# A change to a kernel

A Trainium2 kernel in Tile. Each change is traced through the code before it is run; then its result is given, and at the end why.

## The inputs

From the reference program:

~~~python
D_MODEL = 1024
BATCH = 1
SEQ = 256
DEPTH = 2
N_EVEN = (DEPTH + 1) // 2
N_ODD = DEPTH // 2
N_SUB = 3
D_FF = 2816
EPS = 1e-6
POOL_WINDOWS = (2, 4, 8, 16)
POOL_GROUPS = len(POOL_WINDOWS)
POOL_WIDTH = D_MODEL // 2
POOL_GROUP_DIM = POOL_WIDTH // POOL_GROUPS
DIFF_HEADS = 4
DIFF_HEAD_DIM = 64
DIFF_V_DIM = 2 * DIFF_HEAD_DIM
DIFF_QK_WIDTH = DIFF_HEADS * 2 * DIFF_HEAD_DIM
DIFF_WIDTH = DIFF_HEADS * DIFF_V_DIM
Q_BLOCK = 128
EVEN_IN = POOL_WIDTH + 2 * DIFF_QK_WIDTH + DIFF_WIDTH
EVEN_MIX = POOL_WIDTH + DIFF_WIDTH
MLSTM_HEADS = 4
MLSTM_QK_DIM = 128
MLSTM_V_DIM = 256
MLSTM_CHUNK = 128
MLSTM_QK_WIDTH = MLSTM_HEADS * MLSTM_QK_DIM
MLSTM_V_WIDTH = MLSTM_HEADS * MLSTM_V_DIM
ODD_IN = 2 * MLSTM_QK_WIDTH + 2 * MLSTM_V_WIDTH + 2 * MLSTM_HEADS
ODD_MIX = MLSTM_V_WIDTH
kernel_name = "hybrid_pool_diffattn_mlstm_macaron_adaln"
~~~

The reference program's inputs, by name, type and shape:

~~~text
x: float32 [1, 256, 1024]
c: float32 [1, 1024]
w_mod: float32 [2, 1024, 9216]
b_mod: float32 [2, 9216]
norm_g: float32 [2, 3, 1024]
w_ffn_gate: float32 [2, 2, 1024, 2816]
w_ffn_up: float32 [2, 2, 1024, 2816]
w_ffn_down: float32 [2, 2, 2816, 1024]
w_in_even: float32 [1, 1024, 2048]
w_pool: float32 [1, 4, 128, 128]
pool_scale: float32 [1, 512]
diff_lambda: float32 [1, 4, 64]
diff_subln_g: float32 [1, 128]
w_out_even: float32 [1, 1024, 1024]
w_in_odd: float32 [1, 1024, 3080]
b_gates_odd: float32 [1, 2, 4]
mlstm_norm_g: float32 [1, 1024]
w_out_odd: float32 [1, 1024, 1024]
final_g: float32 [1024]
~~~

## The kernel

This version passes the check below.

~~~python
from contextlib import ExitStack
import concourse.bass as bass
import concourse.tile as tile
from concourse import mybir
from concourse.masks import make_identity
from concourse._compat import with_exitstack
F32 = mybir.dt.float32
F32R = mybir.dt.float32r
AF = mybir.ActivationFunctionType
ALU = mybir.AluOpType
AX = mybir.AxisListType
P = 128
D = 1024
T = 256
KT = D // P
FF = 2816
NF = FF // P
DEPTH = 2
NSUB = 3
EPS = 1e-6
NEG = -1.0e30
CHUNK_UNITS = 16
HALF_UNITS = 8
WINDOWS = (2, 4, 8, 16)
LAMBDA_INIT = 0.2
NH = 4
XC = T + 2
def _blocks(text):
    return [(v[0], int(v[1])) for v in text.split()]
EVEN_IN_ORDER = _blocks("q0 k0 v0 q1 k1 v1 q2 k2 v2 q3 k3 v3 u3 u2 u1 u0")
EVEN_OFF = {"u": 0, "q": 4, "k": 8, "v": 12}
EVEN_OUT_K = (4, 5, 6, 3, 2, 7, 1, 0)
ODD_IN_ORDER = _blocks("k0 q0 v0 v1 k1 q1 v2 v3 k2 q2 v4 v5 k3 q3 v6 v7 o0 o1 o2 o3 o4 o5 o6 o7")
ODD_OFF = {"q": 0, "k": 4, "v": 8, "o": 16}
NSTART = 8
NEARLY = 4
CONST_BASE = 16512
RAW_PHASE, HIGH_PHASE, LOW_PHASE = 128, 448, 192
SKIP = 192
START_BLOCKS = [(f, i) for f in range(NSTART) for i in range(2)]
PACK, PACK2 = {}, {}
def _lay(d, items):
    o = 0
    for n, w in items:
        d[n] = (o, o + w)
        o += w
    return o
NPACK = _lay(PACK, (("norm_g", 48), ("final_g", 8), ("b_mod", 144), ("pool_scale", 4), ("subln_g", 1),
                    ("mlstm_g", 8), ("b_gates", 1)))
NPACK2 = _lay(PACK2, (("w_gates", 64), ("w_pool", 512), ("lam", 256)))
def sweep(blocks, ks, group=2, late=1):
    blocks, ks = list(blocks), list(ks)
    for b in blocks[:group]:
        for k in ks[:-late]:
            yield b, k
    for k in ks[-late:]:
        for b in blocks[:group]:
            yield b, k
    for b in blocks[group:]:
        for k in ks:
            yield b, k
def ffn_blocks():
    return [(f, i) for f in range(NF) for i in range(2)]
def ffn_sweep(first):
    if not first:
        yield from sweep(ffn_blocks(), range(KT))
        return
    for k in range(KT):
        for b in START_BLOCKS:
            yield b, k
    for b in ffn_blocks()[len(START_BLOCKS):]:
        for k in range(KT):
            yield b, k
def weight_units():
    units = []
    for l in range(DEPTH):
        for s in range(2):
            units += [((("gate", "up")[i], l, s), k, f) for (f, i), k in ffn_sweep(l == 0 and s == 0)]
            units += [(("down", l, s), f, n) for n, f in sweep(range(KT), range(NF))]
            if s == 1:
                continue
            if l % 2 == 0:
                units += [(("in_even", l // 2), k, EVEN_OFF[a] + i) for (a, i), k in sweep(EVEN_IN_ORDER, range(KT))]
                units += [(("out_even", l // 2), k, n) for n, k in sweep(range(KT), EVEN_OUT_K, 3, 2)]
            else:
                units += [(("in_odd", l // 2), k, ODD_OFF[a] + i) for (a, i), k in sweep(ODD_IN_ORDER, range(KT))]
                units += [(("out_odd", l // 2), k, n) for n, k in sweep(range(KT), range(KT), 4, 2)]
    return units
def mod_order():
    out = []
    for g in range(0, DEPTH * NSUB * 3, 3):
        norm = [(g + w) * KT + k for k in range(KT) for w in range(2)]
        out += norm
        if g:
            out[-2 * KT:-2 * KT] = [(g - 1) * KT + k for k in range(KT)]
    return out + [(DEPTH * NSUB * 3 - 1) * KT + k for k in range(KT)]
MOD_POINTS = ((8, 8), (41, 32), (72, 44), (104, 56), (124, 68), (145, 72))
def mod_schedule(nchunks):
    out = []
    for j in range(nchunks):
        v = 8.0 if j <= MOD_POINTS[0][0] else 72.0
        for (a, va), (b, vb) in zip(MOD_POINTS, MOD_POINTS[1:]):
            if a < j <= b:
                v = va + (vb - va) * (j - a) / (b - a)
        out.append(int(v + 1e-9))
    return out
@with_exitstack
def trunk_kernel(ctx: ExitStack, tc: tile.TileContext, xT, crow, pack, pack2, wst, mst, outT):
    nc = tc.nc
    nchunks = wst.shape[0]
    const = ctx.enter_context(tc.tile_pool(name="const", bufs=1))
    raw_pool = ctx.enter_context(tc.tile_pool(name="raw", bufs=5))
    wh_pool = ctx.enter_context(tc.tile_pool(name="wh", bufs=4))
    wl_pool = ctx.enter_context(tc.tile_pool(name="wl", bufs=4))
    tmp = ctx.enter_context(tc.tile_pool(name="tmp", bufs=2))
    small = ctx.enter_context(tc.tile_pool(name="small", bufs=2))
    skip = ctx.enter_context(tc.tile_pool(name="skip", bufs=1))
    hids = [ctx.enter_context(tc.tile_pool(name="hid0", bufs=23))]
    skip2 = ctx.enter_context(tc.tile_pool(name="skip2", bufs=1))
    hids.append(ctx.enter_context(tc.tile_pool(name="hid1", bufs=23)))
    ps_one = ctx.enter_context(tc.tile_pool(name="ps_one", bufs=8, space=bass.MemoryType.PSUM))
    uid = [0]
    def nm(s):
        uid[0] += 1
        return f"{s}_{uid[0]}"
    def one():
        return ps_one.tile([P, 512], F32, tag="one", name=nm("one"))
    turn = [0]
    def slot(dt=F32, i=None):
        if i is None:
            i = turn[0] = 1 - turn[0]
        return hids[i].tile([P, T], dt, tag="hid", name=nm("hid"))
    def slots():
        return slot(F32R, 0), slot(F32R, 1)
    def scol(n, w=1, bufs=None):
        kw = {} if bufs is None else {"bufs": bufs}
        return small.tile([P, w], F32, tag=n, name=nm(n), **kw)
    at = [CONST_BASE]
    def fixed(name, w, dt=F32, shape=None):
        at[0] += -(-w * 4 // 32) * 32
        return const.tile(shape or [P, w], dt, name=name)
    def fill(pool, w, name):
        if w:
            pool.tile([P, w // 4], F32, name=name)
    def up_to(phase, mod):
        w = (phase - at[0]) % mod
        at[0] += w
        fill(const, w, nm("fill"))
    modc, xh, xl = [], [], []
    for i in range(2 * KT):
        if i % 2 == 0:
            up_to(RAW_PHASE, 256)
        if i == KT:
            up_to(RAW_PHASE + 256, 512)
        (xh if i < KT else xl).append(fixed(f"x{i}", XC, F32R))
        if i % 2 == 1 and len(modc) < DEPTH * NSUB * 3:
            modc += [fixed(f"mod{len(modc) + j}", KT) for j in range(6)]
    mhalf = fixed("mhalf", 2)
    wgh = fixed("wgh", 64, F32R)
    up_to(HIGH_PHASE, 512)
    xs = [[fixed(f"xs{k}", T, F32R)] for k in range(KT)]
    wgl = fixed("wgl", 64, F32R)
    up_to(LOW_PHASE, 512)
    for k in range(KT):
        xs[k].append(fixed(f"xs{k}l", T, F32R))
    pk = fixed("pk", NPACK)
    pk2 = fixed("pk2", NPACK2)
    cact = fixed("cact", D)
    xa = fixed("xa", KT * T, shape=[P, KT, T])
    x = [xa[:, k, :] for k in range(KT)]
    rext = fixed("rext", XC)
    ident = fixed("ident", P)
    ones = fixed("ones", P)
    gc, hg = fixed("gc", 1), fixed("hg", KT)
    ghalf = fixed("ghalf", DEPTH * NSUB * 3 * KT)
    mask2 = fixed("mask2", P, F32R)
    identr = fixed("identr", P, F32R)
    maskT = fixed("maskT", P)
    tri = fixed("tri", P)
    band = fixed("band", len(WINDOWS) * 3 * P, shape=[P, len(WINDOWS), 3 * P])
    up_to(0, 512)
    fill(skip, SKIP, "skip")
    fill(skip2, (LOW_PHASE - HIGH_PHASE) % 512, "skip2")
    def pcol(n, i=0, w=1):
        if n in PACK:
            return pk[:, PACK[n][0] + i:PACK[n][0] + i + w]
        return pk2[:, PACK2[n][0] + i:PACK2[n][0] + i + w]
    cr = raw_pool.tile([P, 2048], F32, tag="raw", name="cr")[0:1, 0:D]
    nc.scalar.dma_start(cr, crow)
    nc.scalar.dma_start(pk, pack)
    for k in range(0, KT, 4):
        nc.sync.dma_start(xa[:, k:k + 4, :], xT[:, k:k + 4, :])
    nc.vector.memset(ones, 1.0)
    onesr = xs[KT - 1][1]
    nc.vector.tensor_copy(onesr, ones[:, 0:1].broadcast_to([P, T]))
    junk = scol("junk", 1)
    nc.scalar.activation(junk, ones[:, 0:1], AF.Silu)
    warm = one()
    def warm_up(n):
        for _ in range(n):
            tc.keep_in_program_order(nc.tensor.matmul(warm[:, 0:T], lhsT=onesr[:, 0:P], rhs=onesr, start=True,
                                                         stop=True))
    for i in range(2):
        ps = one()
        nc.tensor.matmul(ps, lhsT=ones[0:1, :], rhs=cr[:, i * 512:(i + 1) * 512], start=True, stop=True)
        nc.scalar.activation(cact[:, i * 512:(i + 1) * 512], ps, AF.Silu)
    nc.vector.memset(mhalf, -0.5)
    nc.vector.memset(rext[:, T:XC], 1.0)
    make_identity(nc, ident)
    def constants():
        m3 = tmp.tile([P, 2, 3 * P], F32, tag="sc", name="m3")[:, 0, 0:P]
        g = nc.gpsimd
        def band_mask(w, lo, n, b):
            m = band[:, b, lo:lo + n]
            yield lambda: g.affine_select(out=m, in_=m, pattern=[[1, n]], compare_op=ALU.is_ge, fill=0.0,
                                          base=0, channel_multiplier=-1)
            yield lambda: g.affine_select(out=m, in_=m, pattern=[[-1, n]], compare_op=ALU.is_ge, fill=0.0,
                                          base=w - 1, channel_multiplier=1)
            yield lambda: g.tensor_tensor(out=m[:, 0:P], in0=m[:, 0:P], in1=ident, op=ALU.subtract)
        yield lambda: g.memset(m3, 0.0)
        yield lambda: g.affine_select(out=m3, in_=m3, pattern=[[-1, P]], compare_op=ALU.is_ge, fill=NEG, base=0,
                                      channel_multiplier=1)
        yield lambda: g.tensor_copy(mask2, m3)
        yield lambda: g.tensor_copy(identr, ident)
        yield lambda: g.memset(maskT, 0.0)
        yield lambda: g.affine_select(out=maskT, in_=maskT, pattern=[[1, P]], compare_op=ALU.is_ge,
                                      fill=NEG, base=0, channel_multiplier=-1)
        yield lambda: g.memset(tri, 1.0)
        yield lambda: g.affine_select(out=tri, in_=tri, pattern=[[1, P]], compare_op=ALU.is_ge,
                                      fill=0.0, base=0, channel_multiplier=-1)
        for b, w in enumerate(WINDOWS):
            yield lambda: g.memset(band[:, b, :], 1.0 / w)
            for t in range(w - 1):
                yield lambda: g.memset(band[:, b, t:t + 1], 1.0 / (t + 1))
            for lo, n in ((0, T), (T, P)):
                yield from band_mask(w, lo, n, b)
    def constants_lane(behind):
        for i, piece in enumerate(constants()):
            with tc.issue_after(behind):
                piece()
            if i % 2:
                yield 4
        nc.sync.dma_start(pk2, pack2)
        yield 64
        nc.gpsimd.tensor_copy(wgh, pcol("w_gates", 0, 64))
        nc.gpsimd.tensor_tensor(out=wgl, in0=pcol("w_gates", 0, 64), in1=wgh.bitcast(F32), op=ALU.subtract)
    mod_sched = mod_schedule(nchunks)
    mods = mod_order()
    mod_done = [0]
    mod_wait = []
    def mod_chunk(parts=1):
        m = mod_done[0]
        mod_done[0] += 1
        r = raw_pool.tile([P, 2048], F32, tag="raw", name=nm("rawm"))
        w = 2048 // parts
        for i in range(parts):
            nc.sync.dma_start(r[:, i * w:(i + 1) * w], mst[m][:, i * w:(i + 1) * w])
        mod_wait.append((m, r))
    def mod_column(n):
        g = n // KT
        if g % 3 == 2 and (g // 3) % NSUB != 1:
            return 0.5, ghalf[:, n:n + 1]
        return 1.0, pcol("b_mod", n)
    def mod_sums(keep, sums=None):
        while len(mod_wait) > keep:
            m, r = mod_wait[0]
            if sums is None:
                mod_wait.pop(0)
            for i in range(2) if sums is None else range(sums):
                n = mods[2 * m + i]
                if n in mod_ready:
                    continue
                ri = r[:, i * D:(i + 1) * D]
                factor, first = mod_column(n)
                nc.vector.tensor_tensor_reduce(
                    out=ri, in0=ri, in1=cact, scale=factor, scalar=first,
                    op0=ALU.mult, op1=ALU.add, accum_out=modc[n // KT][:, n % KT:n % KT + 1])
                mod_ready[n] = True
            if sums is not None:
                return
    mod_ready = {}
    def mod_step(fresh):
        if mod_wait and mods[2 * mod_wait[0][0]] in mod_ready:
            mod_sums(len(mod_wait) - 1)
        elif mod_wait and fresh:
            mod_sums(0, 1)
    whs, wls, raws = {}, {}, {}
    loaded, split_done, unit_next = [0], [0], [0]
    look = [2]
    def load_half(i):
        c, sl = i // 2, slice((i % 2) * 1024, (i % 2 + 1) * 1024)
        if i % 2 == 0:
            raws[c] = raw_pool.tile([P, 2048], F32, tag="raw", name=nm("raww"))
            loaded[0] = c + 1
        nc.sync.dma_start(raws[c][:, sl], wst[c][:, sl])
    def high(i):
        whs[i] = wh_pool.tile([P, 1024], F32R, tag="wh", name=nm("wh"))
        nc.scalar.activation(whs[i], raws[i // 2][:, (i % 2) * 1024:(i % 2 + 1) * 1024], AF.Copy)
    def split_to(h):
        while split_done[0] <= min(h, 2 * nchunks - 1):
            i = split_done[0]
            split_done[0] += 1
            c = i // 2
            if loaded[0] <= c:
                while mod_done[0] < mod_sched[c]:
                    mod_chunk()
                raws[c] = raw_pool.tile([P, 2048], F32, tag="raw", name=nm("raww"))
                nc.sync.dma_start(raws[c], wst[c])
                loaded[0] = c + 1
            src = raws[c][:, (i % 2) * 1024:(i % 2 + 1) * 1024]
            if i not in whs:
                high(i)
            wls[i] = wl_pool.tile([P, 1024], F32R, tag="wl", name=nm("wl"))
            ins = nc.vector.tensor_tensor(out=wls[i], in0=src, in1=whs[i].bitcast(F32), op=ALU.subtract)
            with tc.issue_after(ins.ins):
                mod_step(i % 2 == 1)
    lanes = []
    def step(lane):
        try:
            lane[1] = unit_next[0] + next(lane[0])
        except StopIteration:
            lanes.remove(lane)
    def spawn(gen):
        lanes.append([gen, unit_next[0]])
        step(lanes[-1])
    def tick():
        for lane in list(lanes):
            if lane in lanes and lane[1] <= unit_next[0]:
                step(lane)
    def run_until(cond):
        while not cond():
            assert lanes
            for lane in list(lanes):
                if lane in lanes:
                    step(lane)
    def unit():
        u = unit_next[0]
        h = u // HALF_UNITS
        split_to(h + look[0])
        tick()
        unit_next[0] += 1
        sl = slice((u % HALF_UNITS) * P, (u % HALF_UNITS + 1) * P)
        return whs[h][:, sl], wls[h][:, sl]
    def mm3(out, r, start, stop, skip=False):
        wh, wl = unit()
        rh, rl = r
        nc.tensor.matmul(out, lhsT=wh, rhs=rh, start=start, stop=False, skip_group_check=skip)
        nc.tensor.matmul(out, lhsT=wl, rhs=rh, start=False, stop=False, skip_group_check=skip)
        nc.tensor.matmul(out, lhsT=wh, rhs=rl, start=False, stop=stop, skip_group_check=skip)
    def gemm(order, ks, rhs, out, done, early=()):
        ks = list(ks)
        for b, k in order:
            r = (xh[k], xl[k]) if b in early else rhs(k)
            mm3(out(b), r, k == ks[0], k == ks[-1])
            if k == ks[-1]:
                done(b)
    def need_mod(g, k0=0, k1=KT):
        while not all(g * KT + k in mod_ready for k in range(k0, k1)):
            mod_sums(len(mod_wait) - 1)
    A_cols = {}
    def mod_cols(l, s, k):
        if (l, s) not in A_cols:
            A_cols[(l, s)] = scol("acol", KT)
        g = (l * NSUB + s) * 3
        for w in range(2):
            need_mod(g + w, k, k + 1)
        a = A_cols[(l, s)][:, k:k + 1]
        nc.vector.scalar_tensor_tensor(out=a, in0=modc[g + 1][:, k:k + 1], scalar=1.0,
                                       in1=pcol("norm_g", (l * NSUB + s) * KT + k), op0=ALU.add, op1=ALU.mult)
        return a, modc[g][:, k:k + 1]
    stat = {}
    def square(k, eng, alone=False):
        if k == 0:
            stat["acc"], stat["sq"] = tmp.tile([P, XC], F32, tag="acc", name=nm("acc"))[:, 0:T], None
            nc.scalar.activation(stat["acc"], x[k], AF.Square)
            return
        sq = tmp.tile([P, T], F32, tag="sq", name=nm("sq"))
        nc.scalar.activation(sq, x[k], AF.Square)
        if alone:
            stat["sq"] = sq
        else:
            eng.tensor_tensor(out=stat["acc"], in0=stat["acc"], in1=sq, op=ALU.add)
    def prep_x(k, key):
        ak, bk = mod_cols(*key, k)
        bk = bk.broadcast_to([P, 2])
        nc.scalar.activation(xh[k][:, 0:T], x[k], AF.Copy, scale=ak)
        nc.vector.scalar_tensor_tensor(out=xl[k][:, 0:T], in0=x[k], scalar=ak, in1=xh[k][:, 0:T].bitcast(F32),
                                       op0=ALU.mult, op1=ALU.subtract)
        nc.vector.tensor_copy(xh[k][:, T:XC], bk)
        nc.vector.tensor_tensor(out=xl[k][:, T:XC], in0=bk, in1=xh[k][:, T:XC].bitcast(F32), op=ALU.subtract)
    def rstd_cols(ss, n, width, tag):
        v = scol(tag + "v", width)
        nc.vector.tensor_scalar(out=v, in0=ss, scalar1=1.0 / n, scalar2=EPS, op0=ALU.mult, op1=ALU.add)
        r = scol(tag + "r", width)
        nc.gpsimd.tensor_tensor(out=r, in0=v, in1=mhalf[:, 0:width], op=ALU.pow)
        return r
    def stats_sum():
        ps = one()
        for i in range(2):
            sl = slice(i * P, (i + 1) * P)
            parts = [v for v in (stat["acc"], stat["sq"]) if v is not None]
            for j, v in enumerate(parts):
                nc.tensor.matmul(ps[:, i:i + 1], lhsT=v[:, sl], rhs=ones[:, 0:1], start=j == 0,
                                 stop=j == len(parts) - 1)
        r = rstd_cols(ps[:, 0:2], D, 2, "n")
        stat["rcol"] = r
    def stats_bcast():
        ps = one()
        for i in range(2):
            nc.tensor.matmul(ps[:, i * P:(i + 1) * P], lhsT=stat["rcol"][:, i:i + 1].broadcast_to([P, P]), rhs=ident,
                             start=True, stop=True)
        return ps[:, 0:T]
    ready = {"stats": False, "wait": [], "x": -1}
    def stats_lane(wait, key, then=None):
        yield wait
        stats_sum()
        yield 7
        ps = stats_bcast()
        nc.scalar.activation(rext[:, 0:T], ps, AF.Copy)
        ready["stats"] = True
        for f in ready["wait"]:
            f()
        ready["wait"] = []
        if then is not None:
            then()
        shift = modc[(key[0] * NSUB + key[1]) * 3]
        for k in range(KT):
            yield 4
            norm_x(k, rext[:, 0:T], A_cols[key][:, k:k + 1], shift[:, k:k + 1], xs[k])
            ready["x"] = k
    def norm_x(k, r, a, b, to):
        xn = tmp.tile([P, T], F32, tag="sq", name=nm("xn"))
        nc.vector.scalar_tensor_tensor(out=xn, in0=x[k], scalar=a, in1=r, op0=ALU.mult, op1=ALU.mult)
        nc.scalar.activation(to[0], xn, AF.Identity, bias=b)
        nc.vector.scalar_tensor_tensor(out=to[1], in0=xn, scalar=b, in1=to[0].bitcast(F32),
                                       op0=ALU.add, op1=ALU.subtract)
    def normed(k):
        run_until(lambda: ready["x"] >= k)
        return xs[k]
    def after_stats(f):
        if ready["stats"]:
            f()
        else:
            ready["wait"].append(f)
    def residual(l, s, n, ps, nxt):
        nc.vector.scalar_tensor_tensor(out=x[n], in0=ps, scalar=modc[(l * NSUB + s) * 3 + 2][:, n:n + 1], in1=x[n],
                                       op0=ALU.mult, op1=ALU.add)
        if nxt is not None:
            prep_x(n, nxt)
            square(n, nc.gpsimd)
        else:
            square(n, nc.gpsimd, n == KT - 1)
            nc.scalar.activation(fin[:, n, :], x[n], AF.Copy, scale=pcol("final_g", n))
    def to_x(l, s, order, ks, rhs, nxt):
        outs = {}
        def out(n):
            if n not in outs:
                outs[n] = one()
            return outs[n][:, 0:T]
        def done(n):
            if n == 0:
                need_mod((l * NSUB + s) * 3 + 2)
            residual(l, s, n, outs.pop(n)[:, 0:T], nxt)
        gemm(order, ks, rhs, out, done)
    def swiglu(f, hs, gate, bias_g, up, bias_u):
        sg = tmp.tile([P, T], F32, tag="sg", name=nm("sg"))
        nc.scalar.activation(sg, gate, AF.Silu, bias=bias_g)
        h = tmp.tile([P, XC], F32, tag="h", name=nm("h"))[:, 0:T]
        nc.vector.scalar_tensor_tensor(out=h, in0=up, scalar=bias_u, in1=sg, op0=ALU.add, op1=ALU.mult)
        hh, hl = slots()
        nc.scalar.activation(hh[:, 0:T], h, AF.Copy)
        nc.gpsimd.tensor_tensor(out=hl[:, 0:T], in0=h, in1=hh[:, 0:T].bitcast(F32), op=ALU.subtract)
        hs[f] = (hh[:, 0:T], hl[:, 0:T])
    def ffn(l, s, nxt):
        hs, ts = {}, {}
        early = [b for b in ffn_blocks() if b[0] < NEARLY]
        def done(b):
            f, i = b
            if i == 0:
                return
            if b not in early:
                g, u = (ts.pop((f, i))[:, 0:T] for i in range(2))
                swiglu(f, hs, g, 0.0, u, 0.0)
                return
            def evac():
                t = tmp.tile([P, 2, XC], F32, tag="t", name=nm("t"))
                for i in range(2):
                    nc.vector.tensor_tensor(out=t[:, i, :], in0=ts.pop((f, i))[:, 0:XC], in1=rext, op=ALU.mult)
                swiglu(f, hs, t[:, 0, 0:T], t[:, 0, T:T + 1], t[:, 1, 0:T], t[:, 1, T:T + 1])
            after_stats(evac)
        def out(b):
            if b not in ts:
                ts[b] = one()
            return ts[b][:, 0:XC] if b in early else ts[b][:, 0:T]
        ready["stats"], ready["x"] = False, -1
        spawn(stats_lane(15, (l, s)))
        gemm(ffn_sweep(False), range(KT), normed, out, done, early)
        to_x(l, s, sweep(range(KT), range(NF)), range(NF), lambda f: hs[f], nxt)
    def first_ffn(nxt):
        hs, ts, xn = {}, {}, []
        mod_chunk(2)
        for i in range(2):
            load_half(i)
        acc, sq = [slot()[:, 0:T] for _ in range(2)], [slot()[:, 0:T] for _ in range(KT)]
        for k in range(KT):
            to = acc[0] if k == 0 else acc[1] if k == 4 else sq[k]
            if k in (2, 3, 5, 6, 7):
                nc.scalar.activation(to, x[k], AF.Square)
            else:
                nc.vector.tensor_tensor(out=to, in0=x[k], in1=x[k], op=ALU.mult)
            if k % 4:
                last = nc.vector.tensor_tensor(out=acc[k // 4], in0=acc[k // 4], in1=to, op=ALU.add)
                tc.keep_in_program_order(last)
        warm_up(8)
        pss = one()
        for j, v in enumerate(acc):
            for i in range(2):
                tc.keep_in_program_order(
                    nc.tensor.matmul(pss[:, i:i + 1], lhsT=v[:, i * P:(i + 1) * P], rhs=ones[:, 0:1],
                                     start=j == 0 and i == 0, stop=j == 1, skip_group_check=True))
            warm_up((2, 7)[j])
        v = scol("nv", 2)
        with tc.issue_after(last.ins):
            mod_sums(0, 1)
        nv = nc.vector.tensor_scalar(out=v, in0=pss[:, 0:2], scalar1=1.0 / D, scalar2=EPS, op0=ALU.mult, op1=ALU.add)
        tc.keep_in_program_order(nv)
        stat["rcol"] = scol("nr", 2)
        pw = nc.gpsimd.tensor_tensor(out=stat["rcol"], in0=v, in1=mhalf, op=ALU.pow)
        after = nc.vector.tensor_copy(scol("after", 2), stat["rcol"])
        tc.keep_in_program_order(after)
        with tc.issue_after(after.ins):
            mod_sums(0)
        psb = stats_bcast()
        warm_up(4)
        def bank(f):
            if f not in ts:
                ts[f] = one()
            return ts[f]
        def out(b):
            f, i = b
            return bank(f)[:, i * T:(i + 1) * T]
        def done(b):
            f, i = b
            if i == 1:
                t = ts.pop(f)
                swiglu(f, hs, t[:, 0:T], 0.0, t[:, T:2 * T], 0.0)
        order = list(ffn_sweep(True))
        nb = len(START_BLOCKS)
        nh = 2
        look[0] = 0
        for k in range(KT):
            if k:
                mod_chunk()
                mod_sums(0)
            while nh * HALF_UNITS < (k + 1) * nb:
                load_half(nh)
                nh += 1
            a, b = mod_cols(0, 0, k)
            xn.append(slot()[:, 0:T])
            if k == 0:
                for i in range(2):
                    high(i)
            xi = nc.vector.scalar_tensor_tensor(out=xn[k], in0=x[k], scalar=a, in1=psb if k == 0 else rext[:, 0:T],
                                                op0=ALU.mult, op1=ALU.mult)
            xc = nc.scalar.activation(xs[k][0], xn[k], AF.Identity, bias=b)
            if k == 0:
                tc.keep_in_program_order(xc)
                tc.keep_in_program_order(nc.scalar.activation(rext[:, 0:T], psb, AF.Copy))
                with tc.issue_after(xi.ins):
                    split_to(1)
            nc.vector.scalar_tensor_tensor(out=xs[k][1], in0=xn[k], scalar=b, in1=xs[k][0].bitcast(F32),
                                           op0=ALU.add, op1=ALU.subtract)
            split_to(((k + 1) * nb - 1) // HALF_UNITS)
            if k == 0:
                ws = [(out(b), unit(), b) for b, _ in order[0:nb]]
                for j in range(3):
                    for o, (wh, wl), b in ws:
                        tc.keep_in_program_order(
                            nc.tensor.matmul(o, lhsT=wl if j == 1 else wh, rhs=xs[0][j // 2],
                                             start=j == 0 and b[1] == 0, stop=False, skip_group_check=True))
                spawn(constants_lane(pw.ins))
                continue
            for b, _ in order[k * nb:(k + 1) * nb]:
                mm3(out(b), xs[k], False, k == KT - 1, True)
                if k == KT - 1:
                    done(b)
        look[0] = 2
        with tc.issue_after(xi.ins):
            nc.vector.tensor_scalar(out=ghalf, in0=pcol("b_mod", 0, 144), scalar1=0.5, scalar2=None, op0=ALU.mult)
            nc.vector.tensor_scalar(out=gc, in0=pcol("subln_g"), scalar1=1.0 - LAMBDA_INIT, scalar2=None, op0=ALU.mult)
            nc.vector.tensor_scalar(out=hg, in0=pcol("mlstm_g", 0, 8), scalar1=0.5, scalar2=None, op0=ALU.mult)
        gemm(order[KT * nb:], range(KT), lambda k: xs[k], out, done)
        to_x(0, 0, sweep(range(KT), range(NF)), range(NF), lambda f: hs[f], nxt)
    def split_y(src, col):
        yh, yl = slots()
        nc.scalar.activation(yh[:, 0:T], src, AF.Copy, scale=col)
        nc.vector.scalar_tensor_tensor(out=yl[:, 0:T], in0=src, scalar=col, in1=yh[:, 0:T].bitcast(F32),
                                       op0=ALU.mult, op1=ALU.subtract)
        return yh[:, 0:T], yl[:, 0:T]
    def in_proj(key, blocks, then, done):
        outs = {}
        early = blocks[:2 * NEARLY]
        def out(b):
            if b not in outs:
                outs[b] = one()
            return outs[b][:, 0:XC] if b in early else outs[b][:, 0:T]
        def evac(b):
            t = tmp.tile([P, XC], F32, tag="h", name=nm("ti"))
            nc.vector.tensor_tensor(out=t, in0=outs.pop(b)[:, 0:XC], in1=rext, op=ALU.mult)
            done(b, t[:, 0:T], t[:, T:T + 1])
        def landed(b):
            if b in early:
                after_stats(lambda: evac(b))
            else:
                done(b, outs.pop(b)[:, 0:T], 0.0)
        ready["stats"], ready["x"] = False, -1
        spawn(stats_lane(15, key, then))
        gemm(sweep(blocks, range(KT)), range(KT), normed, out, landed, early)
    def keep(src, bias):
        p = slot()
        nc.scalar.activation(p[:, 0:T], src, AF.Identity, bias=bias)
        return p
    def even_mixer(l, nxt):
        lamc = scol("lamc", 4)
        parts, vT, ys = {}, {}, {}
        def scalars():
            for i in range(2):
                la = pcol("lam", 128 * i, 64)
                nc.vector.tensor_tensor_reduce(
                    out=la, in0=la, in1=pcol("lam", 128 * i + 64, 64), scale=1.0, scalar=0.0,
                    op0=ALU.mult, op1=ALU.add, accum_out=lamc[:, i:i + 1])
            nc.scalar.activation(lamc[:, 0:2], lamc[:, 0:2], AF.Exp)
            nc.vector.tensor_tensor(out=lamc[:, 2:3], in0=lamc[:, 1:2], in1=lamc[:, 0:1], op=ALU.subtract)
            nc.vector.tensor_scalar(out=lamc[:, 3:4], in0=lamc[:, 2:3], scalar1=LAMBDA_INIT, scalar2=None,
                                    op0=ALU.subtract)
        def head(h):
            yield 8
            q, kk = parts.pop(("q", h)), parts.pop(("k", h))
            pp = [one(), one()]
            for c in range(2):
                rows = slice(64 * c, 64 * c + 64)
                nc.tensor.matmul(pp[c][:, 0:4 * P].rearrange("p (a b) -> p a b", b=2 * P)[:, :, 0:P], lhsT=identr,
                                 rhs=mask2.rearrange("p (a b) -> p a b", a=1).broadcast_to([P, 2, P]), start=True,
                                 stop=False, skip_group_check=True)
                nc.tensor.matmul(pp[c][:, 0:P], lhsT=q[rows, 0:P], rhs=kk[rows, 0:P], start=False, stop=True,
                                 skip_group_check=True)
                nc.tensor.matmul(pp[c][:, P:3 * P], lhsT=q[rows, P:T], rhs=kk[rows, 0:T], start=False, stop=True,
                                 skip_group_check=True)
            sc = tmp.tile([P, 2, 3 * P], F32, tag="sc", name=nm("sc"))
            cols = (slice(0, P), slice(P, 3 * P))
            mx, nb, sm, r = (small.tile([P, 2, 2], F32, tag=n, name=nm(n)) for n in ("mx", "nb", "sm", "rs"))
            for i in range(2):
                for c in range(2):
                    nc.vector.tensor_reduce(out=mx[:, i, c:c + 1], in_=pp[c][:, cols[i]], axis=AX.X, op=ALU.max)
            nc.vector.tensor_scalar(out=nb, in0=mx, scalar1=-0.125, scalar2=None, op0=ALU.mult)
            for i in range(2):
                for c in range(2):
                    nc.scalar.activation(sc[:, c, cols[i]], pp[c][:, cols[i]], AF.Exp, bias=nb[:, i, c:c + 1],
                                         scale=0.125, accum_out=sm[:, i, c:c + 1])
            nc.vector.reciprocal(r, sm)
            r1 = scol("r1", 2)
            nc.vector.tensor_scalar(out=r1, in0=r[:, :, 1], scalar1=lamc[:, 3:4], scalar2=None, op0=ALU.mult)
            for i in range(2):
                nc.scalar.activation(sc[:, 0, cols[i]], sc[:, 0, cols[i]], AF.Copy, scale=r[:, i, 0:1])
                nc.vector.scalar_tensor_tensor(out=sc[:, 0, cols[i]], in0=sc[:, 1, cols[i]], scalar=r1[:, i:i + 1],
                                               in1=sc[:, 0, cols[i]], op0=ALU.mult, op1=ALU.add)
            yield 28
            pt = one()
            for j in range(3):
                nc.tensor.transpose(out=pt[:, j * P:(j + 1) * P], in_=sc[:, 0, j * P:(j + 1) * P], identity=ident)
            aT = tmp.tile([P, 3 * P], F32, tag="aT", name=nm("aT"), bufs=3)
            nc.scalar.activation(aT, pt[:, 0:3 * P], AF.Copy)
            yield 12
            while h not in vT:
                yield 1
            po = one()
            nc.tensor.matmul(po[:, 0:P], lhsT=aT[:, 0:P], rhs=vT[h][:, 0:P], start=True, stop=True)
            nc.tensor.matmul(po[:, P:T], lhsT=aT[:, P:2 * P], rhs=vT[h][:, 0:P], start=True, stop=False)
            nc.tensor.matmul(po[:, P:T], lhsT=aT[:, 2 * P:3 * P], rhs=vT[h][:, P:T], start=False, stop=True)
            ss = scol("ss", 2)
            oq = slot()
            for i in range(2):
                sl = slice(i * P, (i + 1) * P)
                nc.scalar.activation(oq[:, sl], po[:, sl], AF.Square, accum_out=ss[:, i:i + 1])
            rr = rstd_cols(ss, P, 2, "h")
            for i in range(2):
                sl = slice(i * P, (i + 1) * P)
                nc.scalar.activation(oq[:, sl], po[:, sl], AF.Copy, scale=rr[:, i:i + 1])
            yield 12
            py = one()
            for i in range(2):
                sl = slice(i * P, (i + 1) * P)
                nc.tensor.transpose(out=py[:, sl], in_=oq[:, sl], identity=ident)
            ys[4 + h] = split_y(py[:, 0:T], gc)
        def turn_v(i):
            yield 12
            p = parts.pop(("v", i))
            pt = one()
            for j in range(2):
                nc.tensor.transpose(out=pt[:, j * P:(j + 1) * P], in_=p[:, j * P:(j + 1) * P], identity=ident)
            v = slot()
            nc.scalar.activation(v[:, 0:T], pt[:, 0:T], AF.Copy)
            yield 9
            vT[i] = v
        def pool_group(g, src, bias):
            u = keep(src, bias)
            yield 16
            pz = one()
            for i in range(2):
                sl = slice(i * P, (i + 1) * P)
                nc.tensor.matmul(pz[:, sl], lhsT=u[:, sl], rhs=pcol("w_pool", g * P, P), start=True, stop=True)
            z = slot()
            nc.scalar.activation(z[:, 0:T], pz[:, 0:T], AF.Copy)
            yield 18
            ps = one()
            nc.tensor.matmul(ps[:, 0:P], lhsT=z[:, 0:P], rhs=band[:, g, 0:P], start=True, stop=True)
            nc.tensor.matmul(ps[:, P:T], lhsT=z[:, 0:P], rhs=band[:, g, P:T], start=True, stop=False)
            nc.tensor.matmul(ps[:, P:T], lhsT=z[:, P:T], rhs=band[:, g, T:3 * P], start=False, stop=True)
            ys[g] = split_y(ps[:, 0:T], pcol("pool_scale", g))
        def done(blk, src, bias):
            kind, i = blk
            if kind == "u":
                spawn(pool_group(i, src, bias))
                return
            parts[blk] = keep(src, bias)
            if kind == "v":
                spawn(turn_v(i))
            if kind == "k":
                spawn(head(i))
        def rhs(k):
            run_until(lambda: k in ys)
            return ys[k]
        in_proj((l, 1), EVEN_IN_ORDER, scalars, done)
        to_x(l, 1, sweep(range(KT), EVEN_OUT_K, 3, 2), EVEN_OUT_K, rhs, nxt)
    def odd_mixer(l, nxt):
        st = {"ready": False, "dw": {}, "qw": {}}
        QS = 128.0 ** -0.5
        parts, ST, kTw, qp, hnT, ys = {}, {}, {}, {}, {}, {}
        def new(n):
            return small.tile([P, 2, 4], F32, tag=n, name=nm(n))
        def gates():
            yield 1
            pg = one()
            for k in range(KT):
                sl = slice(8 * k, 8 * k + 8)
                nc.tensor.matmul(pg[0:8, 0:XC], lhsT=wgh[:, sl], rhs=xh[k], start=k == 0, stop=False)
                nc.tensor.matmul(pg[0:8, 0:XC], lhsT=wgh[:, sl], rhs=xl[k], start=False, stop=False)
                nc.tensor.matmul(pg[0:8, 0:XC], lhsT=wgl[:, sl], rhs=xh[k], start=False, stop=k == KT - 1)
            gr = tmp.tile([P, XC], F32, tag="acc", name=nm("gr"))
            gb = small.tile([8, 1], F32, tag="gb", name=nm("gb"))
            nc.vector.tensor_tensor(out=gr[0:8, :], in0=pg[0:8, 0:XC], in1=rext[0:8, :], op=ALU.mult)
            nc.vector.tensor_tensor(out=gb, in0=gr[0:8, T:T + 1], in1=pcol("b_gates")[0:8, :], op=ALU.add)
            nc.scalar.activation(gr[0:8, 0:T], gr[0:8, 0:T], AF.Identity, bias=gb)
            yield 5
            pgt = one()
            for c in range(2):
                nc.tensor.transpose(out=pgt[:, 8 * c:8 * c + 8], in_=gr[0:8, c * P:(c + 1) * P],
                                    identity=ident[0:8, 0:8])
            g = small.tile([P, 2, 8], F32, tag="gt", name=nm("gt"))
            nc.vector.tensor_copy(g.rearrange("p a b -> p (a b)"), pgt[:, 0:16])
            f = g[:, :, 4:8]
            ab, e, u, d, ln, lf = (new(n) for n in ("ab", "e", "u", "d", "ln", "lf"))
            nc.scalar.activation(ab, f, AF.Abs)
            nc.scalar.activation(e, ab, AF.Exp, scale=-1.0)
            nc.vector.tensor_scalar(out=u, in0=e, scalar1=1.0, scalar2=None, op0=ALU.add)
            nc.scalar.activation(ln, u, AF.Ln)
            nc.vector.scalar_tensor_tensor(out=d, in0=u, scalar=-1.0, in1=e, op0=ALU.add, op1=ALU.subtract)
            nc.vector.reciprocal(u, u)
            nc.vector.tensor_tensor(out=d, in0=d, in1=u, op=ALU.mult)
            nc.vector.tensor_tensor(out=ln, in0=ln, in1=d, op=ALU.subtract)
            nc.vector.scalar_tensor_tensor(out=lf, in0=f, scalar=0.0, in1=ln, op0=ALU.min, op1=ALU.subtract)
            yield 24
            pc = one()
            nc.tensor.matmul(pc[:, 0:8], lhsT=tri, rhs=lf.rearrange("p a b -> p (a b)"), start=True, stop=True)
            b, col = new("bb"), new("col")
            nc.vector.tensor_copy(b.rearrange("p a b -> p (a b)"), pc[:, 0:8])
            nc.vector.tensor_tensor(out=col, in0=g[:, :, 0:4], in1=b, op=ALU.subtract)
            yield 5
            pr = one()
            for c in range(2):
                nc.tensor.transpose(out=pr[0:4, c * P:(c + 1) * P], in_=col[:, c, :], identity=ident)
                nc.tensor.transpose(out=pr[0:4, T + c * P:T + (c + 1) * P], in_=b[:, c, :], identity=ident)
            rw = tmp.tile([P, 2, XC], F32, tag="t", name=nm("rw")).rearrange("p a b -> p (a b)")[0:4, 0:512]
            nc.vector.tensor_copy(rw, pr[0:4, :])
            mr = small.tile([4, T], F32, tag="mr", name=nm("mr"), bufs=1)
            mp = small.tile([4, 1], F32, tag="mp", name=nm("mp"))
            zr = small.tile([4, P], F32, tag="zr", name=nm("zr"), bufs=1)
            nc.vector.memset(zr, NEG)
            nc.vector.tensor_tensor_scan(out=mr[:, 0:P], data0=rw[:, 0:P], data1=zr, initial=0.0,
                                         op0=ALU.max, op1=ALU.max)
            nc.vector.tensor_tensor(out=mp, in0=rw[:, T + P - 1:T + P], in1=mr[:, P - 1:P], op=ALU.add)
            nc.vector.tensor_tensor_scan(out=mr[:, P:T], data0=rw[:, P:T], data1=zr, initial=mp,
                                         op0=ALU.max, op1=ALU.max)
            dg = small.tile([4, 2, 4], F32, tag="dg4", name=nm("dg4"))
            nc.vector.tensor_scalar(out=dg[:, 0, :], in0=ident[0:4, 0:4], scalar1=mp, scalar2=None, op0=ALU.mult)
            nc.vector.tensor_scalar(out=dg[:, 1, :], in0=ident[0:4, 0:4], scalar1=mr[:, P - 1:P], scalar2=None,
                                    op0=ALU.mult)
            yield 14
            pm = one()
            nc.tensor.matmul(pm[:, 0:8], lhsT=ones[0:4, :], rhs=dg.rearrange("p a b -> p (a b)"),
                             start=True, stop=True)
            for c in range(2):
                nc.tensor.transpose(out=pm[:, 8 + 4 * c:12 + 4 * c], in_=mr[:, c * P:(c + 1) * P],
                                    identity=ident[0:4, 0:4])
            mc = small.tile([P, 4, 4], F32, tag="mc", name=nm("mc"))
            nc.vector.tensor_copy(mc.rearrange("p a b -> p (a b)"), pm[:, 0:16])
            thr, wc = new("thr"), scol("wc", 4)
            nc.vector.tensor_tensor(out=thr, in0=b, in1=mc[:, 2:4, :], op=ALU.add)
            nc.scalar.activation(thr, thr, AF.Exp, scale=-1.0)
            nc.vector.tensor_tensor(out=wc, in0=col[:, 0, :], in1=mc[:, 1, :], op=ALU.subtract)
            nc.scalar.activation(wc, wc, AF.Exp)
            nc.vector.tensor_scalar(out=wc, in0=wc, scalar1=QS, scalar2=None, op0=ALU.mult)
            for h in range(NH):
                pb4 = one()
                nc.tensor.matmul(pb4[:, 0:T], lhsT=ident[0:4, h:h + 1].broadcast_to([4, P]), rhs=mr,
                                 start=True, stop=True)
                dw, qw = slot(), slot()
                for c in range(2):
                    sl = slice(c * P, (c + 1) * P)
                    nc.vector.tensor_tensor(out=dw[:, sl], in0=maskT, in1=pb4[:, sl], op=ALU.subtract)
                    nc.scalar.activation(dw[:, sl], dw[:, sl], AF.Exp, bias=col[:, c, h:h + 1])
                nc.scalar.activation(qw[:, 0:P], pb4[:, P:T], AF.Exp, bias=mc[:, 0, h:h + 1], scale=-1.0)
                st["dw"][h], st["qw"][h] = dw, qw
                yield 6
            st["thr"], st["wc"], st["ready"] = thr, wc, True
        def head_qk(h):
            yield 10
            while not st["ready"]:
                yield 1
            yield 4 * h
            q, kk = parts.pop(("q", h)), parts.pop(("k", h))
            pq = one()
            ps, pt = pq[:, 0:T], pq[:, T:2 * T]
            for c in range(2):
                sl = slice(c * P, (c + 1) * P)
                nc.tensor.matmul(ps[:, sl], lhsT=kk[:, sl], rhs=q[:, sl], start=True, stop=True)
            s = slot()
            nc.vector.scalar_tensor_tensor(out=s[:, 0:T], in0=ps[:, 0:T], scalar=QS, in1=st["dw"].pop(h)[:, 0:T],
                                           op0=ALU.mult, op1=ALU.mult)
            nc.tensor.transpose(out=pt[:, 0:P], in_=kk[:, 0:P], identity=ident)
            kw, qw = slot(), slot()
            nc.scalar.activation(kw[:, 0:P], pt[:, 0:P], AF.Copy, scale=st["wc"][:, h:h + 1])
            nc.vector.tensor_tensor(out=qw[:, 0:P], in0=q[:, P:T], in1=st["qw"].pop(h)[:, 0:P], op=ALU.mult)
            yield 6
            ST[h], kTw[h], qp[h] = s, kw, qw
        def head_v(h):
            yield 9
            va = tmp.tile([P, 2, XC], F32, tag="t", name=nm("va"))
            pt = one().rearrange("p (a b) -> p a b", a=2)
            for c in range(2):
                for j in range(2):
                    nc.tensor.transpose(out=pt[:, c, j * P:(j + 1) * P],
                                        in_=parts[("v", 2 * h + j)][:, c * P:(c + 1) * P], identity=ident)
            nc.scalar.activation(va[:, :, 0:T], pt[:, :, 0:T], AF.Copy)
            nc.vector.memset(va[:, :, T:T + 1], 1.0)
            yield 6
            while h not in ST:
                yield 1
            NV = T + 1
            pc = one()
            nc.tensor.matmul(pc[:, 0:NV], lhsT=kTw[h][:, 0:P], rhs=va[:, 0, 0:NV], start=True, stop=True)
            cp = tmp.tile([P, XC], F32, tag="acc", name=nm("cp"))
            nc.scalar.activation(cp[:, 0:NV], pc[:, 0:NV], AF.Copy)
            yield 8
            num = [one(), one()]
            nc.tensor.matmul(num[0][:, 0:NV], lhsT=ST[h][:, 0:P], rhs=va[:, 0, 0:NV], start=True, stop=True)
            nc.tensor.matmul(num[1][:, 0:NV], lhsT=ST[h][:, P:T], rhs=va[:, 1, 0:NV], start=True, stop=False)
            nc.tensor.matmul(num[1][:, 0:NV], lhsT=qp[h][:, 0:P], rhs=cp[:, 0:NV], start=False, stop=True)
            r, ss = scol("dr", 2), scol("dss", 2)
            hq = [slot(), slot()]
            for c in range(2):
                nc.scalar.activation(r[:, c:c + 1], num[c][:, T:NV], AF.Abs)
            nc.vector.tensor_tensor(out=r, in0=r, in1=st["thr"][:, :, h], op=ALU.max)
            nc.vector.reciprocal(r, r)
            for c in range(2):
                nc.scalar.activation(hq[c][:, 0:T], num[c][:, 0:T], AF.Square, scale=r[:, c:c + 1],
                                     accum_out=ss[:, c:c + 1])
            rr = rstd_cols(ss, T, 2, "h")
            nc.vector.tensor_tensor(out=rr, in0=rr, in1=r, op=ALU.mult)
            for c in range(2):
                nc.scalar.activation(hq[c][:, 0:T], num[c][:, 0:T], AF.Copy, scale=rr[:, c:c + 1])
            yield 26
            pt = one().rearrange("p (a b) -> p a b", a=2)
            for j in range(2):
                for c in range(2):
                    nc.tensor.transpose(out=pt[:, j, c * P:(c + 1) * P], in_=hq[c][:, j * P:(j + 1) * P],
                                        identity=ident)
            for j in range(2):
                hn = slot()
                nc.scalar.activation(hn[:, 0:T], pt[:, j, 0:T], AF.Copy, scale=hg[:, 2 * h + j:2 * h + j + 1])
                hnT[2 * h + j] = hn
        def done(blk, src, bias):
            kind, i = blk
            if kind == "o":
                th = slot()
                nc.scalar.activation(th[:, 0:T], src, AF.Tanh, scale=0.5)
                spawn(gate_h(i, th))
                return
            parts[blk] = keep(src, bias)
            if kind == "q":
                spawn(head_qk(i))
            if kind == "v" and i % 2 == 1:
                spawn(head_v(i // 2))
        def gate_h(i, th):
            while i not in hnT:
                yield 1
            y = slot()[:, 0:T]
            nc.vector.scalar_tensor_tensor(out=y, in0=th[:, 0:T], scalar=1.0, in1=hnT[i][:, 0:T],
                                           op0=ALU.add, op1=ALU.mult)
            yh, yl = slots()
            nc.scalar.activation(yh[:, 0:T], y, AF.Copy)
            nc.vector.tensor_tensor(out=yl[:, 0:T], in0=y, in1=yh[:, 0:T].bitcast(F32), op=ALU.subtract)
            ys[i] = (yh[:, 0:T], yl[:, 0:T])
        def rhs(k):
            run_until(lambda: k in ys)
            return ys[k]
        in_proj((l, 1), ODD_IN_ORDER, lambda: spawn(gates()), done)
        to_x(l, 1, sweep(range(KT), range(KT), 4, 2), range(KT), rhs, nxt)
    fin = None
    for l in range(DEPTH):
        if l == 0:
            first_ffn((l, 1))
        else:
            ffn(l, 0, (l, 1))
        if l % 2 == 0:
            even_mixer(l, (l, 2))
        else:
            odd_mixer(l, (l, 2))
        last = l + 1 == DEPTH
        if last:
            fin = raw_pool.tile([P, KT, T], F32, tag="raw", name="fin")
        ffn(l, 2, None if last else (l + 1, 0))
    warm = one()
    def warm_end(n):
        for _ in range(n):
            tc.keep_in_program_order(nc.tensor.matmul(warm[:, 0:T], lhsT=xs[0][0][:, 0:P], rhs=xs[1][0], start=True,
                                                      stop=True))
    pss = one()
    for j, v in enumerate((stat["acc"], stat["sq"])):
        for i in range(2):
            tc.keep_in_program_order(
                nc.tensor.matmul(pss[:, i:i + 1], lhsT=v[:, i * P:(i + 1) * P], rhs=ones[:, 0:1],
                                 start=j == 0 and i == 0, stop=j == 1, skip_group_check=True))
        warm_end((6, 9)[j])
    stat["rcol"] = rstd_cols(pss[:, 0:2], D, 2, "n")
    ps = stats_bcast().rearrange("p (a t) -> p a t", a=1)
    nc.scalar.activation(rext[:, 0:T], ps[:, 0, :], AF.Copy)
    rb = rext[:, 0:T].rearrange("p (a t) -> p a t", a=1)
    for eng, src, k, w in ((nc.vector, ps, 0, 1), (nc.gpsimd, rb, 6, 2), (nc.vector, ps, 1, 2), (nc.vector, ps, 3, 2),
                           (nc.vector, ps, 5, 1)):
        eng.tensor_tensor(out=fin[:, k:k + w, :], in0=src.broadcast_to([P, w, T]), in1=fin[:, k:k + w, :], op=ALU.mult)
        nc.sync.dma_start(outT[:, k:k + w, :], fin[:, k:k + w, :])
def kernel(**inputs):
    import numpy as np
    import concourse.bacc as _bacc
    import concourse.tile as _tile
    from concourse.bass_utils import run_bass_kernel_spmd as _run
    a = {k: np.asarray(v) for k, v in inputs.items()}
    mats = {}
    for l in range(DEPTH):
        for s in range(2):
            mats[("gate", l, s)] = a["w_ffn_gate"][l, s]
            mats[("up", l, s)] = a["w_ffn_up"][l, s]
            mats[("down", l, s)] = a["w_ffn_down"][l, s]
    mats[("in_even", 0)] = a["w_in_even"][0]
    mats[("out_even", 0)] = a["w_out_even"][0]
    mats[("in_odd", 0)] = a["w_in_odd"][0]
    mats[("out_odd", 0)] = a["w_out_odd"][0]
    units = weight_units()
    nchunks = -(-len(units) // CHUNK_UNITS)
    wst = np.zeros((nchunks, P, CHUNK_UNITS, P), np.float32)
    for u, (m, r, c) in enumerate(units):
        wst[u // CHUNK_UNITS, :, u % CHUNK_UNITS, :] = mats[m][r * P:(r + 1) * P, c * P:(c + 1) * P]
    wst = wst.reshape(nchunks, P, CHUNK_UNITS * P)
    wm = a["w_mod"].transpose(0, 2, 1).reshape(DEPTH * 9 * KT, P, D)[mod_order()]
    mst = np.ascontiguousarray(wm.reshape(-1, 2, P, D).transpose(0, 2, 1, 3)).reshape(-1, P, 2 * D)
    def cols(v):
        return np.ascontiguousarray(v.reshape(-1, P).T)
    pack, pack2 = np.zeros((P, NPACK), np.float32), np.zeros((P, NPACK2), np.float32)
    def put(n, v):
        to, at = (pack, PACK[n]) if n in PACK else (pack2, PACK2[n])
        to[:, at[0]:at[1]] = v
    put("norm_g", cols(a["norm_g"]))
    put("final_g", cols(a["final_g"]))
    put("b_mod", cols(a["b_mod"]))
    put("pool_scale", cols(a["pool_scale"]))
    put("subln_g", cols(a["diff_subln_g"]))
    put("mlstm_g", cols(a["mlstm_norm_g"]))
    pack[:8, PACK["b_gates"][0]] = a["b_gates_odd"].reshape(8)
    put("w_gates", a["w_in_odd"][0][:, 3072:3080].reshape(KT, P, 8).transpose(1, 0, 2).reshape(P, 64))
    put("w_pool", a["w_pool"][0].transpose(1, 0, 2).reshape(P, 512))
    put("lam", np.broadcast_to(a["diff_lambda"].reshape(1, 256), (P, 256)))
    arrays = {
        "xT": np.ascontiguousarray(a["x"][0].T.reshape(KT, P, T).transpose(1, 0, 2)),
        "crow": np.ascontiguousarray(a["c"].reshape(1, D)),
        "pack": pack, "pack2": pack2, "wst": wst, "mst": mst,
    }
    nc = _bacc.Bacc("TRN2", target_bir_lowering=False, num_devices=1)
    args = [nc.dram_tensor(n, v.shape, F32, kind="ExternalInput").ap() for n, v in arrays.items()]
    args.append(nc.dram_tensor("outT", (P, KT, T), F32, kind="ExternalOutput").ap())
    with _tile.TileContext(nc) as tc:
        trunk_kernel(tc, *args)
    r = _run(nc, [arrays], core_ids=[0])
    o = np.asarray(r.results[0]["outT"])
    return np.ascontiguousarray(o.transpose(1, 0, 2).reshape(D, T).T).reshape(1, T, D)
~~~

## The check

Each version is built for the chip and then run in the instruction-level simulator with its race detector on. The run must end, and the outputs must be finite and agree with the reference within bounds. A version can fail by a data race, a semaphore race, a deadlock, NaN or inf, wrong values, a read of memory that it has not written, or a refusal by the build. The simulator fills memory that was never written with NaN and refuses most reads of bytes that still belong to an earlier tile. Tile gives a tile its slot at its first write; tiles of one tag take their slots in the order in which the code first writes them, while other ready work may be reordered; a deadlock over slots is found when the kernel is built.

## Change 1, to the kernel above

~~~diff
--- before.py
+++ after.py
@@ -94,7 +94,7 @@
         if g:
             out[-2 * KT:-2 * KT] = [(g - 1) * KT + k for k in range(KT)]
     return out + [(DEPTH * NSUB * 3 - 1) * KT + k for k in range(KT)]
-MOD_POINTS = ((8, 8), (41, 32), (72, 44), (104, 56), (124, 68), (145, 72))
+MOD_POINTS = ((8, 8), (41, 32), (72, 45), (111, 63), (124, 68), (145, 72))
 def mod_schedule(nchunks):
     out = []
     for j in range(nchunks):
@@ -234,16 +234,19 @@
                 yield lambda: g.memset(band[:, b, t:t + 1], 1.0 / (t + 1))
             for lo, n in ((0, T), (T, P)):
                 yield from band_mask(w, lo, n, b)
-    def constants_lane(behind):
-        for i, piece in enumerate(constants()):
-            with tc.issue_after(behind):
-                piece()
-            if i % 2:
-                yield 4
-        nc.sync.dma_start(pk2, pack2)
-        yield 64
-        nc.gpsimd.tensor_copy(wgh, pcol("w_gates", 0, 64))
-        nc.gpsimd.tensor_tensor(out=wgl, in0=pcol("w_gates", 0, 64), in1=wgh.bitcast(F32), op=ALU.subtract)
+    pieces = []
+    def some_constants(behind, n=5):
+        if not pieces:
+            nc.sync.dma_start(pk2, pack2)
+            pieces.extend(constants())
+            pieces.append(lambda: nc.gpsimd.tensor_copy(wgh, pcol("w_gates", 0, 64)))
+            pieces.append(lambda: nc.gpsimd.tensor_tensor(out=wgl, in0=pcol("w_gates", 0, 64), in1=wgh.bitcast(F32),
+                                                          op=ALU.subtract))
+            pieces.append(None)
+        with tc.issue_after(behind):
+            for _ in range(n):
+                if pieces[0] is not None:
+                    pieces.pop(0)()
     mod_sched = mod_schedule(nchunks)
     mods = mod_order()
     mod_done = [0]
@@ -469,8 +472,9 @@
         nc.vector.scalar_tensor_tensor(out=h, in0=up, scalar=bias_u, in1=sg, op0=ALU.add, op1=ALU.mult)
         hh, hl = slots()
         nc.scalar.activation(hh[:, 0:T], h, AF.Copy)
-        nc.gpsimd.tensor_tensor(out=hl[:, 0:T], in0=h, in1=hh[:, 0:T].bitcast(F32), op=ALU.subtract)
+        low = nc.gpsimd.tensor_tensor(out=hl[:, 0:T], in0=h, in1=hh[:, 0:T].bitcast(F32), op=ALU.subtract)
         hs[f] = (hh[:, 0:T], hl[:, 0:T])
+        return low
     def ffn(l, s, nxt):
         hs, ts = {}, {}
         early = [b for b in ffn_blocks() if b[0] < NEARLY]
@@ -543,7 +547,9 @@
             f, i = b
             if i == 1:
                 t = ts.pop(f)
-                swiglu(f, hs, t[:, 0:T], 0.0, t[:, T:2 * T], 0.0)
+                low = swiglu(f, hs, t[:, 0:T], 0.0, t[:, T:2 * T], 0.0)
+                if f >= NSTART:
+                    some_constants(low.ins)
         order = list(ffn_sweep(True))
         nb = len(START_BLOCKS)
         nh = 2
@@ -578,7 +584,6 @@
                         tc.keep_in_program_order(
                             nc.tensor.matmul(o, lhsT=wl if j == 1 else wh, rhs=xs[0][j // 2],
                                              start=j == 0 and b[1] == 0, stop=False, skip_group_check=True))
-                spawn(constants_lane(pw.ins))
                 continue
             for b, _ in order[k * nb:(k + 1) * nb]:
                 mm3(out(b), xs[k], False, k == KT - 1, True)
~~~

### Trace

1. The diff, hunk by hunk.
   - `MOD_POINTS`: the middle points become (72, 45) and (111, 63). This moves the loads of `mst` chunks through the tag `raw` (5 slots).
   - `constants_lane` becomes `pieces` and `some_constants(behind, n=5)`. These touch `pk2`, `band`, `mask2`, `identr`, `maskT`, `tri`, `m3` (tag `sc`), `wgh` and `wgl`.
   - `swiglu` returns its GpSimd subtract `low`.
   - `done` in `first_ffn` calls `some_constants(low.ins)` for `f >= NSTART`.
   - `spawn(constants_lane(pw.ins))` is removed.

2. `MOD_POINTS`. Could five `raw` slots now be overrun?
   - The slopes are 13/31 over j 41..72, 18/39 over 72..111, 5/13 over 111..124 and 4/21 after that. Each is below one mod chunk per weight chunk.
   - `split_to` calls `mod_step(i % 2 == 1)` twice per weight chunk. The odd half sums column 0 through `mod_sums(0, 1)`. The next half finds it in `mod_ready` and finishes with `mod_sums(len(mod_wait) - 1)`. One mod chunk therefore drains per weight chunk.
   - At j=104 the value is int(45 + 18*32/39) = 59, where it was 56. The columns are loaded earlier, never later, so `need_mod` still finds them. The ends remain 8 and 72, and `mods` holds 144 columns in 72 chunks, so the index stays in range.

3. The number of pieces. Are all of them issued?
   - The fixed ones run from `g.memset(m3, 0.0)` to the `tri` select, which is 8.
   - Each window gives 1 memset, w-1 column memsets and 2*3 mask steps, so w+6. Over 2, 4, 8 and 16 that is 30+24 = 54. The total is 62, plus two for `wgh` and `wgl`, so 64 and then `None`.
   - The calls come at f = 8..21, once each when i == 1: 14 calls of 5, room for 70. The first call issues pieces 0..4 and the thirteenth the last four. The fourteenth sees `None`, which stays at `pieces[0]`, so no pop hits an empty list and the list is not refilled.

4. `swiglu` and `low`. `nc.gpsimd.tensor_tensor` is kept and returned, and `.ins` is used as with `last.ins` elsewhere. The other caller ignores the result. `issue_after` adds edges on the instruction's own engine; every piece is a GpSimd instruction, so each queues behind that subtract. The subtract depends on the FFN operands and on no constant. No cycle follows.

5. `pk2`. Does `wgh` read it before it lands? `nc.sync.dma_start(pk2, pack2)` is traced in the first call, and the readers through `pcol("w_gates", 0, 64)` come twelve calls later in code order, on a tile that Tile tracks. The DMA lies outside the `issue_after` block. `w_pool` and `lam` are first read in `even_mixer`, after `first_ffn` returns.

6. `m3`, `mask2`, `identr`, `tri`, `maskT`. The first call takes m3's memset, its select, the two copies and maskT's memset. The second takes the maskT select, the `tri` pair and the start of `band`. Their lambdas close over names bound once (`m3`, `g`), and the first reader (`head`) is built after `first_ffn`. The `sc` tile `m3` is written before any `sc` tile of `head`.

7. The `band` pieces. The old lane ran each piece while the generator stood at its `yield`: `for i, piece in enumerate(constants())` followed by `piece()`. Now `pieces.extend(constants())` exhausts the generator before any call. What do the lambdas hold at call time?
   - `yield lambda: g.memset(band[:, b, :], 1.0 / w)` reads `b` and `w` of the frame of `constants`, and the column lambda also reads `t`. Python looks these up when the lambda is called.
   - After exhaustion the frame holds b = 3, w = 16, t = 14.
   - In `band_mask` the names `w, lo, n, b, m` belong to a fresh frame per call, each with `m = band[:, b, lo:lo + n]`. These keep their own window, so the selects still address band 0, 1, 2 and 3.

8. By hand with these values.
   - First window (w=2): piece 8, meant for band 0, executes `memset(band[:, 3, :], 1/16)`. Piece 9 executes `memset(band[:, 3, 14:15], 1/15)`.
   - Piece 10, the last of the second call, is `affine_select(out=m, in_=m, ...)` with m = `band[:, 0, 0:256]`.
   - Middle window (w=8, b=2): again a fill of band 3 and seven memsets of column 14 there, then the selects on `band[:, 2, ...]`.
   - Last window: band 3 is filled with 1/16 and column 14 with 1/15, fifteen times over. Its columns 0..13 stay at 1/16 instead of 1/(t+1).

9. Does anything else write bands 0..2 first? `band` is a `fixed` tile in `const`, with one buffer. Its only writers are the two memset lambdas and the masks' in-place operations. Piece 10 thus reads 256 columns of `band[:, 0]` that nothing has written. No earlier tile owned them, since `const` is the first pool and is held throughout. The simulator has filled them with NaN, and the select keeps its input where the condition holds.

10. How far does it travel? `pool_group` uses `band[:, g, 0:P]` as a matmul operand for g = 0..2, so the unwritten values would reach `ys[g]`, the residual and `outT`. The wrong first columns of band 3 would give finite wrong values for g = 3. Both come later than piece 10.

11. The removed spawn. `unit()` still calls `tick()`, which tolerates an empty `lanes`. The assert in `run_until` runs only after `stats_lane` has been spawned by a later stage. `pw` is now unused, and this is harmless.

12. Weighing. The schedule, the piece count, the `pk2` order and the lanes hold. The late binding of `b`, `w` and `t` is certain on every schedule. The first thing met is the GpSimd select on `band[:, 0, 0:256]`, whose bytes were never written. NaN after it is the consequence, and the wrong band 3 values rank last. The forecast is a read of unwritten memory, with NaN as the nearest alternative label.

Verdict before the run: it reads memory that it has not written, or goes out of bounds (chance of passing: 3 in 100).

### Result

The version read memory that it had not written, or went out of bounds.

~~~text
RuntimeError: Attempt to read data for sbuf tensor band_161 (id: 73) accessed memory that's uninitialized
~~~

## Trying a fix

Steps 7 to 9 found it: the message's band_161 (id 73) is the fixed tile `band`, whose windows 0 to 2 are never filled because the late-bound memsets all address window 3. The two lambdas must bind `b`, `w` and `t` when created.

~~~diff
--- before.py
+++ after.py
@@ -230,7 +230,7 @@
                                       fill=0.0, base=0, channel_multiplier=-1)
         for b, w in enumerate(WINDOWS):
-            yield lambda: g.memset(band[:, b, :], 1.0 / w)
+            yield lambda b=b, w=w: g.memset(band[:, b, :], 1.0 / w)
             for t in range(w - 1):
-                yield lambda: g.memset(band[:, b, t:t + 1], 1.0 / (t + 1))
+                yield lambda b=b, t=t: g.memset(band[:, b, t:t + 1], 1.0 / (t + 1))
             for lo, n in ((0, T), (T, P)):
                 yield from band_mask(w, lo, n, b)
~~~

Each memset now keeps its own window and column, so every band is filled before its selects. The `band_mask` lambdas already had a frame per call. The piece count stays 64 against room for 70, and no tile is added. The build already succeeded with this schedule, which speaks against a deadlock; a later fault hidden by the early stop is the small remaining risk. Chance of passing: 95 in 100.

The patched version passed the check.

The run confirms the cure: with the defaults binding `b`, `w` and `t`, each window gets its own fill and the check passes, though the patched version was not run on a chip. It gives up nothing of the change; the pieces still queue behind `low`. The `MOD_POINTS` hunk passed only together with the rest, so no run tested it alone.

## Why change 1 failed

The rule is Python's: a lambda looks up a name of its enclosing frame when it is called, so collecting the lambdas first leaves them with the last loop values. Before the change `piece()` ran while `constants` stood suspended at the matching `yield`, and the names held the right values.

That piece 10 is the instruction refused is likely, since the message gives no instruction.

The code settles that a chip would be harmed (not run): the first three windows would hold leftover bytes and window 3 wrong first columns.

The trace in hindsight. The forecast was right. Step 7 decided it, by separating the lambdas of `constants` from the fresh frames of `band_mask`; step 9 carried it to the unwritten read.

One slip, in step 8: "Piece 10, the last of the second call". The first call issues pieces 0 to 4 and the second 5 to 9, so piece 10 opens the third call, at f = 10. The outcome does not change.

These counts hold: 8 + 54 + 2 = 64 pieces, 14 calls with room for 70, and 59 against 56 at j = 104. The second fault named, `band` 3's columns 0 to 13 left at 1/16, has the same cause, and the same bindings mend it in the patched version. That version keeps the `MOD_POINTS` change, so its pass supports step 2.

To carry over. When a generator that yields lambdas is collected into a list instead of being run step by step, check which names each lambda reads from the generator's frame: after exhaustion they hold the last loop values, while names in a per-call inner frame keep theirs.
